# A change to a kernel

A Trainium2 kernel in Tile. Each change is traced through the code before it is run; then its result is given, and at the end why.

## The inputs

From the reference program:

~~~python
D_MODEL = 1024
BATCH = 1
SEQ = 1024
DEPTH = 1
MEM_LEN = 256
FOX_HEAD_DIM = 64
FOX_WIDTH = D_MODEL // 2
FOX_HEADS = FOX_WIDTH // FOX_HEAD_DIM
HGRN_KDIM = 128
HGRN_VDIM = 128
HGRN_WIDTH = D_MODEL - FOX_WIDTH
HGRN_HEADS = HGRN_WIDTH // HGRN_VDIM
IN_COLS = 3 * FOX_WIDTH + FOX_HEADS + 4 * HGRN_WIDTH
XATTN_HEADS = 4
XATTN_HEAD_DIM = D_MODEL // XATTN_HEADS
D_FF = 2816
CONV_WIDTH = 3
Q_BLOCK = 128
HGRN_CHUNK = 64
LN_EPS = 1e-5
RMS_EPS = 1e-6
ALPHA = (2.0 * DEPTH) ** 0.25
BETA = (8.0 * DEPTH) ** -0.25
kernel_name = 'hymba_fox_hgrn2_convffn_deepnorm'
_drawn_inputs = setup_inputs
def setup_inputs(seed: int = 0) -> dict:
    key = jax.random.key(seed)
    ks = jax.random.split(key, 24)
    f32 = jnp.float32
    nrm = lambda k, shp, s: jax.random.normal(k, shp, f32) * s
    d_is = D_MODEL ** -0.5
    col_scale = jnp.concatenate([
        jnp.ones((2 * FOX_WIDTH,), f32), jnp.full((FOX_WIDTH,), BETA, f32),
        jnp.ones((FOX_HEADS + 2 * HGRN_WIDTH,), f32), jnp.full((HGRN_WIDTH,), BETA, f32),
        jnp.ones((HGRN_WIDTH,), f32)])
    kv_scale = jnp.concatenate([jnp.ones((D_MODEL,), f32), jnp.full((D_MODEL,), BETA, f32)])
    return {
        'x': nrm(ks[0], (BATCH, SEQ, D_MODEL), 1.0),
        'mem': nrm(ks[1], (BATCH, MEM_LEN, D_MODEL), 1.0),
        'w_in': nrm(ks[2], (DEPTH, D_MODEL, IN_COLS), d_is) * col_scale,
        'b_fox_f': jax.random.uniform(ks[3], (DEPTH, FOX_HEADS), f32, 1.0, 4.0),
        'hgrn_lb_logits': nrm(ks[4], (DEPTH + 1, HGRN_WIDTH), 0.5),
        'hgrn_norm_g': 1.0 + nrm(ks[5], (DEPTH, HGRN_WIDTH), 0.02),
        'w_out': nrm(ks[6], (DEPTH, D_MODEL, D_MODEL), d_is * BETA),
        'ln1_g': 1.0 + nrm(ks[7], (DEPTH, D_MODEL), 0.02),
        'ln1_b': nrm(ks[8], (DEPTH, D_MODEL), 0.02),
        'xa_wq': nrm(ks[9], (DEPTH, D_MODEL, D_MODEL), d_is),
        'xa_wkv': nrm(ks[10], (DEPTH, D_MODEL, 2 * D_MODEL), d_is) * kv_scale,
        'xa_wo': nrm(ks[11], (DEPTH, D_MODEL, D_MODEL), d_is * BETA),
        'ln2_g': 1.0 + nrm(ks[12], (DEPTH, D_MODEL), 0.02),
        'ln2_b': nrm(ks[13], (DEPTH, D_MODEL), 0.02),
        'ffn_w_up': nrm(ks[14], (DEPTH, D_MODEL, 2 * D_FF), d_is),
        'ffn_conv_w': nrm(ks[15], (DEPTH, CONV_WIDTH, 2 * D_FF), CONV_WIDTH ** -0.5),
        'ffn_conv_b': nrm(ks[16], (DEPTH, 2 * D_FF), 0.02),
        'ffn_w_down': nrm(ks[17], (DEPTH, D_FF, D_MODEL), D_FF ** -0.5 * BETA),
        'ln3_g': 1.0 + nrm(ks[18], (DEPTH, D_MODEL), 0.02),
        'ln3_b': nrm(ks[19], (DEPTH, D_MODEL), 0.02),
    }
def setup_inputs(seed=0):
    import zlib
    import numpy as np
    out = dict(_drawn_inputs(seed))
    spreads = {}
    factors = {'hgrn_norm_g': 21.463,
     'ln1_g': 2.74,
     'ln1_b': 2.898,
     'ln2_g': 2.772,
     'ffn_conv_b': 6.77,
     'ln3_g': 8.447,
     'ln3_b': 8.259,
     'ln2_b': 6.306}
    for name, (base, spread) in spreads.items():
        noise = np.random.default_rng([zlib.crc32(name.encode()), seed]).standard_normal(out[name].shape)
        drawn = base * np.exp(spread * noise) if base else spread * noise
        out[name] = __import__('jax').numpy.asarray(drawn.astype(out[name].dtype))
    for name, factor in factors.items():
        out[name] = (out[name] * factor).astype(out[name].dtype)
    return out
~~~

## The kernel

This version passes the check below.

~~~python
import math
from contextlib import ExitStack
from itertools import chain, islice
import concourse.bass as bass
import concourse.tile as tile
from concourse import mybir
from concourse.masks import make_identity
from concourse._compat import with_exitstack
F32 = mybir.dt.float32
F32R = mybir.dt.float32r
U8 = mybir.dt.uint8
AF = mybir.ActivationFunctionType
ALU = mybir.AluOpType
P = 128
S = 1024
D = 1024
ALPHA = 2.0 ** 0.25
LN_EPS = 1e-5
RMS_EPS = 1e-6
FAR = 1e30
D_FF = 2816
NF = D_FF // P
NSLOT = 47
FOX_RING, LAST_RING = 10, 10
HP = 0
WT = [1.6, 2.6, 3.6, 4.6]
WRING = 4
KV1, KV2 = 2, 2
WO0 = -8.0
H0R, HR, FR, KR, XR = 1.8, 1.1, 1.25, 1.6, 1.5
PV = "t"
C_FQ, C_FK, C_FV, C_FF = 0, 512, 1024, 1536
C_HQ, C_HF, C_HI, C_HG = 1544, 2056, 2568, 3080
class Slots:
    def __init__(self, pool, n):
        self.pool = pool
        self.free_list = list(range(n))
        self.where = {}
        self.count = 0
    def get(self, shape, dtype=F32, name="t"):
        i = self.free_list.pop(0)
        self.count += 1
        t = self.pool.tile(shape, dtype, tag=f"slot{i}", name=f"{name}_{self.count}", bufs=1)
        self.where[id(t)] = (i, t)
        return t
    def reserve(self, n):
        sub = Slots(self.pool, 0)
        sub.free_list = [self.free_list.pop(0) for _ in range(n)]
        sub.count = 100000 + self.count * 100
        return sub
    def give_back(self, sub):
        assert not sub.where
        self.free_list += sub.free_list
    def put(self, *tiles):
        for t in tiles:
            i, _ = self.where.pop(id(t))
            self.free_list.append(i)
@with_exitstack
def hybrid_block(ctx: ExitStack, tc: tile.TileContext, x, mem, w_in, b_fox_f, lb_logits, norm_g, w_out,
                 ln1_g, ln1_b, xa_wq, xa_wkv, xa_wo, ln2_g, ln2_b, w_up, conv_w, conv_b, w_down,
                 ln3_g, ln3_b, out):
    nc = tc.nc
    x, mem, w_in, w_out = x[0], mem[0], w_in[0], w_out[0]
    xa_wq, xa_wkv, xa_wo = xa_wq[0], xa_wkv[0], xa_wo[0]
    w_up, conv_w, w_down, out = w_up[0], conv_w[0], w_down[0], out[0]
    const = ctx.enter_context(tc.tile_pool(name="const", bufs=1))
    rawp = ctx.enter_context(tc.tile_pool(name="rawp", bufs=3))
    slotp = ctx.enter_context(tc.tile_pool(name="slotp", bufs=1))
    small = ctx.enter_context(tc.tile_pool(name="small", bufs=4))
    psum = ctx.enter_context(tc.tile_pool(name="psum", bufs=2, space=bass.MemoryType.PSUM))
    dram = ctx.enter_context(tc.tile_pool(name="dram", bufs=1, space=bass.MemoryType.DRAM))
    slots = Slots(slotp, NSLOT)
    get, put = slots.get, slots.put
    wslots = slots.reserve(WRING)
    def bank(tag, shape=(P, 512)):
        if tag == "S" and shape[1] == 512:
            return bank(tag, (P, 1024))[:, :512]
        return psum.tile(list(shape), F32, tag=tag, name=f"ps_{tag}", bufs={"pj": 1, "t": 3, "S": 2}[tag])
    nc.scalar.preload_act_table_set("natural_log_exp_and_others")
    ident = const.tile([P, P], F32, name="ident")
    make_identity(nc, ident)
    tri = const.tile([P, P], F32, name="tri")
    nc.gpsimd.memset(tri, 0.0)
    nc.gpsimd.affine_select(tri, tri, [[-1, P]], ALU.is_ge, FAR, base=0, channel_multiplier=1)
    LEVELS = [64, 32, 16, 8, 4, 2, 1]
    lmask = const.tile([P, 8, 64], U8, name="lmask")
    mtmp = const.tile([P, P], F32, name="mtmp")
    for li, m in enumerate(LEVELS):
        nb = 64 // m
        v = mtmp[:, :64].rearrange("p (b r) -> p b r", r=m)
        nc.gpsimd.memset(mtmp, 1.0)
        nc.gpsimd.affine_select(v, v, [[-2 * m, nb], [0, m]], ALU.is_ge, 0.0, base=0, channel_multiplier=1)
        nc.gpsimd.affine_select(v, v, [[2 * m, nb], [0, m]], ALU.is_ge, 0.0, base=m - 1, channel_multiplier=-1)
        nc.vector.tensor_copy(lmask[:, li, :], mtmp[:, :64])
    imask = const.tile([P, P], U8, name="imask")
    nc.vector.tensor_copy(imask, ident)
    mhalf = const.tile([P, 4], F32, name="mhalf")
    nc.gpsimd.memset(mhalf, -0.5)
    def load_rows_T(dst, parts):
        rows = get([P, P], name="prow")
        n = 0
        for ap in parts:
            nc.gpsimd.dma_start(rows[n:n + ap.shape[0], :], ap)
            n += ap.shape[0]
        ps = bank("t")
        nc.tensor.transpose(ps[:, :n], rows[:n, :], ident[:n, :n])
        nc.vector.tensor_copy(dst, ps[:, :n])
        put(rows)
    x1_dram = dram.tile([S, D], F32, name="x1_dram")
    x2_dram = dram.tile([S, D], F32, name="x2_dram")
    c_dram = dram.tile([8, S], F32, name="c_dram")
    mix_dram = [dram.tile([D, 512], F32, name=f"mix{t}") for t in range(2)]
    att_dram = [dram.tile([D, 512], F32, name=f"att{t}") for t in range(2)]
    def mm(o, l, r, start, stop):
        nc.tensor.matmul(o, l, r, start=start, stop=stop)
    def mm3(o, lh, ll, rh, rl, start, stop):
        mm(o, lh, rh, start, False)
        mm(o, lh, rl, False, False)
        mm(o, ll, rh, False, stop)
    def split(src, h, l, lo="pool"):
        nc.scalar.copy(h, src)
        eng = nc.gpsimd if lo == "pool" else nc.vector
        eng.tensor_tensor(l, src, h.bitcast(F32), ALU.subtract)
    def load_w(ap, col, lo="pool"):
        raw = rawp.tile([P, 8, P], F32, tag="raw", name="raw")
        nc.sync.dma_start(raw, ap[:, col:col + P].rearrange("(k p) c -> p k c", p=P))
        h, l = wslots.get([P, 8, P], F32R, "wh"), wslots.get([P, 8, P], F32R, "wl")
        split(raw, h, l, lo)
        return h, l
    def load_rows(ap, row, lo="pool"):
        raw = rawp.tile([P, D], F32, tag="raw", name="raw")
        nc.sync.dma_start(raw, ap[row:row + P, :])
        h, l = get([P, D], F32R, "wh"), get([P, D], F32R, "wl")
        split(raw, h, l, lo)
        return h, l
    def new_xT():
        return [[[get([P, 2, 512], F32R, "xT") for _ in range(2)] for _ in range(4)] for _ in range(2)]
    def transpose_tile(nat, st, xT):
        half, c = divmod(st, 4)
        for q in range(2):
            ps = bank("t")
            for k in range(4):
                kk = 4 * q + k
                nc.tensor.transpose(ps[:, k * P:(k + 1) * P], nat[:, kk * P:(kk + 1) * P], ident)
            for j in range(2):
                h, l = xT[half][2 * q + j]
                src = ps[:, j * 256:(j + 1) * 256].rearrange("p (k s) -> p k s", k=2)
                cs = slice(c * P, (c + 1) * P)
                nc.scalar.copy(h[:, :, cs], src)
                nc.vector.tensor_tensor(l[:, :, cs], src, h[:, :, cs].bitcast(F32), ALU.subtract)
    def xk(xT, half, k):
        h, l = xT[half][k // 2]
        return h[:, k % 2, :], l[:, k % 2, :]
    def proj_half(w, xT, half, ps):
        wh, wl = w
        for k in range(8):
            rh, rl = xk(xT, half, k)
            mm3(ps, wh[:, k, :], wl[:, k, :], rh, rl, k == 0, k == 7)
    class Stream:
        def __init__(self, todo, ahead=1, lo="pool"):
            self.todo, self.ready, self.ahead, self.lo, self.hp = list(todo), [], ahead, lo, 0
        def load(self):
            if self.todo:
                ap, col = self.todo.pop(0)
                with tc.high_priority(offset=self.hp):
                    self.ready.append((col, load_w(ap, col, self.lo)))
                self.hp = HP
        def take(self, col, ahead=None):
            ahead = self.ahead if ahead is None else ahead
            while self.todo and len(self.ready) < 1 + ahead:
                self.load()
            c, w = self.ready.pop(0)
            assert c == col
            return w
    def proj(stream, col, xT, consume, tags=("pj", "pj")):
        wh, wl = w = stream.take(col)
        for half in range(2):
            ps = bank(tags[half])
            for k in range(8):
                rh, rl = xk(xT, half, k)
                mm3(ps, wh[:, k, :], wl[:, k, :], rh, rl, k == 0, k == 7)
                if k < 7:
                    yield 0.65
            consume(half, ps)
            yield 0.65
        wslots.put(*w)
    def interleave(main, filler, rate, due=0.0):
        for weight in main:
            due += rate * weight
            while due > 0.0:
                due -= next(filler, 1e9)
        for _ in filler:
            pass
    def run(steps):
        for _ in steps:
            pass
    def hs(half):
        return slice(half * 512, (half + 1) * 512)
    win = Stream([(w_in, c + h * P) for h in range(4) for c in (C_HF, C_HQ, C_HG)]
                 + [(w_in, c + p * P) for p in range(4) for c in (C_FV, C_FQ, C_FK)])
    win.load()
    xT = new_xT()
    for st in range(8):
        xt = get([P, D], name="x")
        (nc.sync if st % 2 == 0 else nc.scalar).dma_start(xt, x[st * P:(st + 1) * P, :])
        transpose_tile(xt, st, xT)
        put(xt)
    par = const.tile([P, 12], F32, name="par")
    cw = const.tile([P, 3, 2 * NF], F32, name="cw")
    cb = const.tile([P, 2 * NF], F32, name="cb")
    bff = const.tile([8, 1], F32, name="bff")
    with nc.allow_non_contiguous_dma(reason="eight gate biases"):
        nc.gpsimd.dma_start(bff, b_fox_f.rearrange("o h -> h o"))
    load_rows_T(par, [lb_logits[0].rearrange("(h p) -> h p", p=P), lb_logits[1].rearrange("(h p) -> h p", p=P),
                      norm_g[0].rearrange("(h p) -> h p", p=P)])
    lbr = par[:, 0:8].rearrange("p (r h) -> p r h", r=2)
    gn = par[:, 8:12]
    lb = const.tile([P, 4], F32, name="lb")
    oml = const.tile([P, 4], F32, name="oml")
    lmx = const.tile([P, 4], F32, name="lmx")
    le = const.tile([P, 2, 4], F32, name="le")
    nc.vector.tensor_tensor(lmx, lbr[:, 0], lbr[:, 1], ALU.max)
    nc.vector.tensor_tensor(le[:, 0], lbr[:, 0], lmx, ALU.subtract)
    nc.vector.tensor_tensor(le[:, 1], lbr[:, 1], lmx, ALU.subtract)
    nc.scalar.activation(le, le, AF.Exp)
    nc.vector.tensor_tensor(lmx, le[:, 0], le[:, 1], ALU.add)
    nc.vector.reciprocal(lmx, lmx)
    nc.vector.tensor_tensor(lb, le[:, 0], lmx, ALU.mult)
    nc.vector.tensor_scalar(oml, lb, -1.0, 1.0, ALU.mult, ALU.add)
    nc.vector.tensor_scalar(lb, lb, 1e-19, None, ALU.max)
    def log_sig_parts(z, L):
        nc.scalar.activation(L, z, AF.Abs)
        nc.scalar.activation(L, L, AF.Exp, scale=-1.0)
        nc.scalar.activation(L, L, AF.Ln, bias=1.0)
    hv = []
    def hgrn_proj(h, tags=("pj", "pj")):
        z = get([P, S], name="z")
        yield from proj(win, C_HF + h * P, xT, lambda half, ps: nc.scalar.copy(z[:, hs(half)], ps), tags)
        L = get([P, S], name="L")
        lf = get([P, S], name="lf")
        log_sig_parts(z, L)
        nc.vector.scalar_tensor_tensor(lf, z, 0.0, L, ALU.min, ALU.subtract)
        nc.scalar.activation(lf, lf, AF.Exp)
        nc.scalar.activation(lf, lf, AF.Ln, scale=oml[:, h:h + 1], bias=lb[:, h:h + 1])
        k = z
        nc.vector.scalar_tensor_tensor(k, z, 0.0, L, ALU.max, ALU.add)
        nc.scalar.activation(k, k, AF.Exp, scale=-1.0)
        put(L)
        cum = get([P, 8, P], name="cum")
        nc.vector.tensor_tensor_scan(cum.rearrange("p c s -> p (c s)"), creset.rearrange("p c s -> p (c s)"), lf, 0.0,
                                     ALU.mult, ALU.add)
        put(lf)
        q = get([P, S], name="q")
        yield from proj(win, C_HQ + h * P, xT,
                        lambda half, ps: nc.scalar.activation(q[:, hs(half)], ps, AF.Copy, scale=oml[:, h:h + 1]), tags)
        G = get([P, S], name="G")
        yield from proj(win, C_HG + h * P, xT, lambda half, ps: nc.scalar.copy(G[:, hs(half)], ps), tags)
        L = get([P, S], name="L")
        log_sig_parts(G, L)
        nc.vector.scalar_tensor_tensor(L, G, 0.0, L, ALU.min, ALU.subtract)
        nc.scalar.activation(L, L, AF.Exp)
        nc.vector.scalar_tensor_tensor(G, G, gn[:, h:h + 1], L, ALU.mult, ALU.mult)
        put(L)
        heads[h] = k, cum, q, G
    heads = {}
    def hgrn_main(h):
        k, cum, q, G = heads.pop(h)
        cumf = cum.rearrange("p c s -> p (c s)")
        qe = get([P, 8, P], name="qe")
        nc.scalar.activation(qe, cum, AF.Exp)
        nc.vector.tensor_tensor(qe, qe, q.rearrange("p (c s) -> p c s", c=8), ALU.mult)
        ST = get([P, 8, P], name="ST")
        nc.gpsimd.memset(ST, 0.0)
        for li, m in enumerate(LEVELS):
            nb = S // (2 * m)
            X = get([P, S], name="X")
            Xv = X.rearrange("p (b t m) -> p b t m", t=2, m=m)
            cv = cumf.rearrange("p (b t m) -> p b t m", t=2, m=m)
            kv_ = k.rearrange("p (b t m) -> p b t m", t=2, m=m)
            qv = q.rearrange("p (b t m) -> p b t m", t=2, m=m)
            mid = cv[:, :, 0, m - 1:m].to_broadcast([P, nb, m])
            nc.vector.tensor_tensor(Xv[:, :, 1, :], cv[:, :, 1, :], mid, ALU.subtract)
            if m > 1:
                nc.vector.tensor_tensor(Xv[:, :, 0, :], mid, cv[:, :, 0, :], ALU.subtract)
                nc.scalar.activation(X, X, AF.Exp)
                nc.vector.tensor_tensor(Xv[:, :, 0, :], Xv[:, :, 0, :], kv_[:, :, 0, :], ALU.mult)
            else:
                nc.scalar.activation(Xv[:, :, 1, :], Xv[:, :, 1, :], AF.Exp)
            nc.vector.tensor_tensor(Xv[:, :, 1, :], Xv[:, :, 1, :], qv[:, :, 1, :], ALU.mult)
            lhs = X if m > 1 else k
            ps = bank("t")
            nbc = 64 // m
            for c in range(8):
                mm(ps[:, c * 64:(c + 1) * 64].rearrange("p (b m) -> p b m", m=m), lhs[:, c * P:(c + 1) * P],
                   Xv[:, c * nbc:(c + 1) * nbc, 1, :], True, True)
                yield 3.0 / 8
            dst = ST.rearrange("p c (b t m) -> p c b t m", t=2, m=m)
            nc.vector.copy_predicated(
                dst[:, :, :, 1, :],
                lmask[:, li, :].rearrange("p (b m) -> p b m", m=m).unsqueeze(1).to_broadcast([P, 8, nbc, m]),
                ps.rearrange("p (c b m) -> p c b m", c=8, m=m))
            put(X)
        ps = bank("S", (P, 1024))
        for c in range(8):
            mm(ps[:, c * P:(c + 1) * P], k[:, c * P:(c + 1) * P], q[:, c * P:(c + 1) * P], True, True)
        nc.vector.copy_predicated(ST, imask[:, None, :].to_broadcast([P, 8, P]),
                                  ps.rearrange("p (c t) -> p c t", c=8))
        put(q)
        yield 2.0
        kd = get([P, 8, P], name="kd")
        nc.vector.tensor_tensor(kd, cum[:, :, P - 1:P].to_broadcast([P, 8, P]), cum, ALU.subtract)
        nc.scalar.activation(kd, kd, AF.Exp)
        nc.vector.tensor_tensor(kd, kd, k.rearrange("p (c s) -> p c s", c=8), ALU.mult)
        el = small.tile([P, 8], F32, tag="el", name="el", bufs=2)
        nc.scalar.activation(el, cum[:, :, P - 1], AF.Exp)
        kdT = get([P, 8, P], name="kdT")
        for b in range(2):
            ps = bank("t")
            for c in range(4):
                nc.tensor.transpose(ps[:, c * P:(c + 1) * P], kd[:, 4 * b + c, :], ident)
            nc.scalar.copy(kdT[:, 4 * b:4 * b + 4, :].rearrange("p c s -> p (c s)"), ps)
        put(kd)
        state = get([P, 8, P], name="state")
        for b in range(2):
            ps = bank("S", (P, 1024))
            for c in range(4 * b, min(4 * b + 4, 7)):
                mm(ps[:, (c % 4) * P:(c % 4 + 1) * P], kdT[:, c, :], hv[h][:, c, :], True, True)
            for c in range(4 * b, min(4 * b + 4, 7)):
                src = ps[:, (c % 4) * P:(c % 4 + 1) * P]
                if c == 0:
                    nc.vector.tensor_copy(state[:, 1, :], src)
                else:
                    nc.vector.scalar_tensor_tensor(state[:, c + 1, :], state[:, c, :], el[:, c:c + 1], src,
                                                   ALU.mult, ALU.add)
        put(kdT, k, cum)
        yield 4.0
        for b in range(2):
            ps = bank("S", (P, 1024))
            on = get([P, 2, 4, P], name="on")
            ss = small.tile([P, 4], F32, tag="ss", name="ss")
            for c in range(4):
                cc = 4 * b + c
                o = ps[:, c * P:(c + 1) * P]
                mm(o, ST[:, cc, :], hv[h][:, cc, :], True, cc == 0)
                if cc:
                    mm(o, qe[:, cc, :], state[:, cc, :], False, True)
                nc.scalar.activation(on[:, 0, c, :], o, AF.Square, accum_out=ss[:, c:c + 1])
            rs = small.tile([P, 4], F32, tag="rs", name="rs")
            nc.gpsimd.tensor_scalar(rs, ss, 1.0 / P, RMS_EPS, ALU.mult, ALU.add)
            nc.gpsimd.tensor_tensor(rs, rs, mhalf, ALU.pow)
            nc.vector.tensor_tensor(on[:, 1], ps[:, :512].rearrange("p (c v) -> p c v", c=4),
                                    rs.unsqueeze(2).to_broadcast([P, 4, P]), ALU.mult)
            pt = bank("t")
            for c in range(4):
                nc.tensor.transpose(pt[:, c * P:(c + 1) * P], on[:, 1, c, :], ident)
            om = on[:, 0].rearrange("p c s -> p (c s)")
            nc.vector.tensor_tensor(om, pt, G[:, hs(b)], ALU.mult)
            nc.sync.dma_start(mix_dram[b][(4 + h) * P:(5 + h) * P, :], om)
            put(on)
            yield 2.5
        put(ST, qe, state, G, hv[h])
    creset = get([P, 8, P], F32, name="creset")
    nc.gpsimd.memset(creset, 1.0)
    nc.gpsimd.memset(creset[:, :, 0:1], 0.0)
    def forget_gates():
        wff = rawp.tile([P, 8, 8], F32, tag="wff", name="wff", bufs=1)
        with nc.allow_non_contiguous_dma(reason="eight gate columns"):
            nc.gpsimd.dma_start(wff, w_in[:, C_FF:C_FF + 8].rearrange("(k p) c -> p k c", p=P))
        wf = get([P, 8, P], F32R, "wf")
        nc.vector.memset(wf.bitcast(F32), 0.0)
        nc.scalar.copy(wf[:, :, 0:8], wff)
        nc.vector.tensor_tensor(wf[:, :, 32:40], wff, wf[:, :, 0:8].bitcast(F32), ALU.subtract)
        ff = get([8, S], name="ff")
        fe = get([8, S], name="fe")
        for half in range(2):
            ps = bank("pj")
            for k in range(8):
                rh, rl = xk(xT, half, k)
                mm(ps, wf[:, k, :], rh, k == 0, False)
                mm(ps, wf[:, k, :], rl, False, k == 7)
            nc.scalar.copy(fe[:, hs(half)], ps[32:40, :])
            nc.vector.scalar_tensor_tensor(ff[:, hs(half)], ps[0:8, :], bff, fe[:, hs(half)], ALU.add, ALU.add)
            yield 3.5
        put(wf)
        fu = get([8, S], name="fu")
        fl = get([8, S], name="fl")
        nc.scalar.activation(fe, ff, AF.Abs)
        nc.scalar.activation(fe, fe, AF.Exp, scale=-1.0)
        nc.vector.tensor_scalar(fu, fe, 1.0, None, ALU.add)
        nc.scalar.activation(fl, fu, AF.Ln)
        nc.vector.scalar_tensor_tensor(fe, fu, -1.0, fe, ALU.add, ALU.subtract)
        nc.scalar.activation(fu, fl, AF.Exp, scale=-1.0)
        nc.vector.tensor_tensor(fe, fe, fu, ALU.mult)
        nc.vector.tensor_tensor(fl, fl, fe, ALU.subtract)
        nc.vector.scalar_tensor_tensor(fl, ff, 0.0, fl, ALU.min, ALU.subtract)
        nc.vector.memset(fe, -1.0)
        nc.vector.memset(fu, 1.0)
        nc.vector.tensor_tensor_scan(fe, fu, fl, 0.0, ALU.mult, ALU.add)
        nc.gpsimd.dma_start(c_dram, fe)
        put(ff, fe, fu, fl)
    def hgrn_values():
        hv.extend(get([P, 8, P], name="hv") for _ in range(4))
        wv = []
        for kq in range(4):
            raws = []
            for k in (2 * kq, 2 * kq + 1):
                raw = rawp.tile([P, 512], F32, tag="raw", name="raw")
                nc.sync.dma_start(raw, w_in[k * P:(k + 1) * P, C_HI:C_HI + 512])
                t = get([P, 2, 512], F32R, "wv")
                split(raw, t[:, 0], t[:, 1])
                wv.append(t)
        for st in range(8):
            half, c = divmod(st, 4)
            ps = bank("S" if st % 2 else "pj")
            for k in range(8):
                lh, ll = xk(xT, half, k)
                cs = slice(c * P, (c + 1) * P)
                mm3(ps, lh[:, cs], ll[:, cs], wv[k][:, 0], wv[k][:, 1], k == 0, k == 7)
            for h in range(4):
                nc.scalar.copy(hv[h][:, st, :], ps[:, h * P:(h + 1) * P])
            yield 5.2
        put(*wv)
    half_rows = [slice(0, 64), slice(64, 128)]
    def decay(head):
        t = slots.get([P, S], name="cbc")
        nc.sync.dma_start(t, c_dram[head:head + 1, :].to_broadcast([P, S]))
        return t
    def fox_proj(p):
        vT = get([P, S], name="vT")
        yield from proj(win, C_FV + p * P, xT, lambda half, ps: nc.scalar.copy(vT[:, hs(half)], ps))
        V = [get([P, 8, P], F32R, "V") for _ in range(2)]
        for b in range(2):
            ps = bank("t")
            for c in range(4):
                st = 4 * b + c
                nc.tensor.transpose(ps[:, c * P:(c + 1) * P], vT[:, st * P:(st + 1) * P], ident)
            pv = ps.rearrange("p (c e) -> p c e", c=4)
            for j in range(2):
                vh = V[j][:, 4 * b:4 * b + 4, 64 * j:64 * j + 64]
                vl = V[j][:, 4 * b:4 * b + 4, 64 - 64 * j:128 - 64 * j]
                nc.scalar.copy(vh, pv[:, :, 64 * j:64 * j + 64])
                nc.vector.tensor_tensor(vl, pv[:, :, 64 * j:64 * j + 64], vh.bitcast(F32), ALU.subtract)
        put(vT)
        Q = [get([P, S], F32R, "Q") for _ in range(2)]
        def take_q(half, ps):
            for j in range(2):
                me, ot = half_rows[j], half_rows[1 - j]
                nc.scalar.activation(Q[j][me, hs(half)], ps[me, :], AF.Copy, scale=-0.125)
                nc.vector.scalar_tensor_tensor(Q[j][ot, hs(half)], ps[me, :], -0.125,
                                               Q[j][me, hs(half)].bitcast(F32), ALU.mult, ALU.subtract)
        yield from proj(win, C_FQ + p * P, xT, take_q)
        cbc = [decay(2 * p)] + ([decay(2 * p + 1)] if p == 3 else [])
        KH = [get([P, S], F32R, "KH") for _ in range(2)]
        KL = [get([P, S], F32R, "KL") for _ in range(2)]
        def take_k(half, ps):
            for j in range(2):
                me, ot = half_rows[j], half_rows[1 - j]
                cs = hs(half)
                nc.scalar.copy(KH[j][me, cs], ps[me, :])
                nc.vector.tensor_tensor(KL[j][me, cs], ps[me, :], KH[j][me, cs].bitcast(F32), ALU.subtract)
                nc.sync.dma_start(KH[j][ot, cs].bitcast(F32), KH[j][me, cs].bitcast(F32))
                nc.sync.dma_start(KL[j][ot, cs].bitcast(F32), KL[j][me, cs].bitcast(F32))
        yield from proj(win, C_FK + p * P, xT, take_k)
        pairs[p] = V, Q, KH, KL, cbc
    pairs = {}
    def fox_attend(p, by_head=True):
        V, Q, KH, KL, cbc = pairs.pop(p)
        om = slots.get([P, S], name="om")
        ring = slots.reserve(FOX_RING if by_head else LAST_RING)
        get, put = ring.get, ring.put
        def attend(j, jq, cbc):
            me, ot = half_rows[j], half_rows[1 - j]
            pr = []
            for i in (2 * jq, 2 * jq + 1):
                n = (i + 1) * P
                ps = bank("S", (P, 1024))
                for o in range(0, n, 512):
                    w = max(256, min(512, n - o))
                    lhs = Q[j][:, i * P:(i + 1) * P]
                    mm(ps[:, o:o + w], lhs, KH[j][:, o:o + w], True, False)
                    mm(ps[:, o:o + w], lhs, KL[j][:, o:o + w], False, True)
                pt = get([P, S], name="p")
                mx = small.tile([P, 4], F32, tag="mx", name="mx")
                dg = slice(i * P, n)
                cdg = small.tile([P, P], F32, tag="cdg", name="cdg", bufs=2)
                nc.gpsimd.tensor_tensor(cdg, cbc[:, dg], tri, ALU.add)
                nc.vector.tensor_tensor_reduce(pt[:, dg], ps[:, dg], cdg, 1.0, 3e38,
                                               ALU.add, ALU.min, mx[:, 0:1])
                m = mx[:, 0:1]
                if i:
                    nc.vector.tensor_tensor_reduce(pt[:, :i * P], ps[:, :i * P], cbc[:, :i * P], 1.0, m,
                                                   ALU.add, ALU.min, mx[:, 1:2])
                    m = mx[:, 1:2]
                nc.scalar.activation(pt[:, :n], pt[:, :n], AF.Exp, scale=-1.0, bias=m, accum_out=mx[:, 3:4])
                rs = small.tile([P, 1], F32, tag="rs1", name="rs1")
                nc.vector.reciprocal(rs, mx[:, 3:4])
                nc.vector.tensor_scalar(pt[:, :n], pt[:, :n], rs, None, ALU.mult)
                if i % 2 == 0:
                    nc.gpsimd.memset(pt[:, n:n + P], 0.0)
                pr.append(pt)
            PT = []
            for kk in range(jq + 1):
                tp = bank("t")
                for kt in range(2):
                    for a in range(2):
                        c = 2 * kk + kt
                        nc.tensor.transpose(tp[:, (2 * kt + a) * P:(2 * kt + a + 1) * P],
                                            pr[a][:, c * P:(c + 1) * P], ident)
                t = get([P, 2, 512], F32R, "PT")
                nc.scalar.copy(t[:, 0], tp)
                nc.vector.tensor_tensor(t[:, 1], tp, t[:, 0].bitcast(F32), ALU.subtract)
                PT.append(t)
            put(*pr)
            po = bank(PV)
            for kt in range(2 * jq + 2):
                for hl in range(2):
                    mm(po[:, :256], V[j][:, kt, :], PT[kt // 2][:, hl, (kt % 2) * 256:(kt % 2) * 256 + 256],
                       kt == 0 and hl == 0, kt == 2 * jq + 1 and hl == 1)
            put(*PT)
            qs = slice(jq * 256, jq * 256 + 256)
            nc.scalar.copy(om[me, qs], po[ot, :256])
            nc.vector.tensor_tensor(om[me, qs], po[me, :256], om[me, qs], ALU.add)
        if by_head:
            for j in range(2):
                for jq in range(4):
                    attend(j, jq, cbc[j])
                    if jq == 1 and j == 0:
                        cbc.append(decay(2 * p + 1))
                    yield WT[jq]
                slots.put(cbc[j], Q[j], KH[j], KL[j], V[j])
            for t in range(2):
                nc.sync.dma_start(mix_dram[t][p * P:(p + 1) * P, :], om[:, hs(t)])
        else:
            for jq in range(4):
                for j in range(2):
                    attend(j, jq, cbc[j])
                    yield WT[jq]
                if jq % 2:
                    nc.sync.dma_start(mix_dram[jq // 2][p * P:(p + 1) * P, :], om[:, hs(jq // 2)])
            slots.put(*cbc, *Q, *KH, *KL, *V)
        slots.give_back(ring)
        slots.put(om)
    wxa = Stream([(xa_wkv, c * P) for c in range(16)] + [(xa_wq, c * P) for c in range(8)])
    KT, VM, wout, wo = [], [], [], []
    def memory_kv():
        mT = [[get([P, 4, 256], F32R, "mT") for _ in range(2)] for _ in range(2)]
        for mt, mn in enumerate(mems):
            for q in range(2):
                ps = bank("t")
                for k in range(4):
                    nc.tensor.transpose(ps[:, k * P:(k + 1) * P], mn[:, (4 * q + k) * P:(4 * q + k + 1) * P], ident)
                src = ps.rearrange("p (k s) -> p k s", k=4)
                h, l = (t[:, :, mt * P:(mt + 1) * P] for t in mT[q])
                nc.scalar.copy(h, src)
                nc.vector.tensor_tensor(l, src, h.bitcast(F32), ALU.subtract)
            put(mn)
            yield 1.0
        KT.extend([get([P, 4, 256], F32R, "KT") for _ in range(2)] for _ in range(2))
        VM.extend([get([P, 2, 512], F32R, "VM") for _ in range(2)] for _ in range(2))
        for c in range(16):
            wh, wl = wxa.take(c * P)
            ps = bank("S" if c % 2 and c >= KV1 else "pj")
            for k in range(8):
                mm3(ps[:, :256], wh[:, k, :], wl[:, k, :], mT[k // 4][0][:, k % 4, :], mT[k // 4][1][:, k % 4, :],
                    k == 0, k == 7)
            wslots.put(wh, wl)
            q, r = divmod(c % 8, 4)
            if c < 8:
                h, l = KT[q][0][:, r, :], KT[q][1][:, r, :]
                nc.scalar.copy(h, ps[:, :256])
                nc.vector.tensor_tensor(l, ps[:, :256], h.bitcast(F32), ALU.subtract)
            else:
                vt = small.tile([P, 256], F32, tag="vt", name="vt", bufs=2)
                nc.scalar.copy(vt, ps[:, :256])
                tp = bank("t")
                for mt in range(2):
                    nc.tensor.transpose(tp[:, mt * P:(mt + 1) * P], vt[:, mt * P:(mt + 1) * P], ident)
                src = tp[:, :256].rearrange("p (m c) -> p m c", m=2)
                h, l = (t[:, :, r * P:(r + 1) * P] for t in VM[q])
                nc.scalar.copy(h, src)
                nc.vector.tensor_tensor(l, src, h.bitcast(F32), ALU.subtract)
            yield 2.8
        put(*[t for p in mT for t in p])
    def out_rows(weight, w, n=8):
        for _ in range(n):
            w.append(load_rows(weight, len(w) * P, "dve"))
    def drop(xTh):
        for pair in xTh:
            put(*pair)
    run(hgrn_proj(0, ("pj", "S")))
    interleave(hgrn_main(0), chain(forget_gates(), hgrn_values(), hgrn_proj(1)), H0R)
    for h in range(1, 4):
        interleave(hgrn_main(h), hgrn_proj(h + 1) if h < 3 else fox_proj(0), HR)
    put(creset)
    for p in range(3):
        interleave(fox_attend(p), fox_proj(p + 1), FR)
    drop(xT[0])
    drop(xT[1])
    mems = [get([P, D], name="mem") for _ in range(2)]
    for mt in range(2):
        nc.sync.dma_start(mems[mt], mem[mt * P:(mt + 1) * P, :])
    kv = memory_kv()
    interleave(fox_attend(3, by_head=False), islice(kv, KV1 + 2), KR)
    for i, _ in enumerate(kv):
        if len(wout) < 8 and i % KV2 == 0:
            out_rows(w_out, wout, 1)
    out_rows(w_out, wout, 8 - len(wout))
    def load_gb(g, b):
        gt, bt = get([P, D], name="g"), get([P, D], name="b")
        nc.scalar.dma_start(gt, g.to_broadcast([P, D]))
        nc.scalar.dma_start(bt, b.to_broadcast([P, D]))
        return gt, bt
    def layer_norm(y, g, b, scale="dve", add="dve"):
        st = small.tile([P, 2, 6], F32, tag="bn", name="bn")
        mv = small.tile([P, 4], F32, tag="mv", name="mv")
        for j in range(2):
            nc.vector.bn_stats(st[:, j, :], y[:, hs(j)])
        nc.vector.bn_aggr(mv[:, 0:2], st)
        nc.gpsimd.tensor_scalar(mv[:, 2:3], mv[:, 1:2], LN_EPS, None, ALU.add)
        nc.gpsimd.tensor_tensor(mv[:, 2:3], mv[:, 2:3], mhalf[:, 0:1], ALU.pow)
        if scale == "act":
            nc.vector.scalar_tensor_tensor(mv[:, 3:4], mv[:, 0:1], -1.0, mv[:, 2:3], ALU.mult, ALU.mult)
            nc.scalar.activation(y, y, AF.Identity, scale=mv[:, 2:3], bias=mv[:, 3:4])
        else:
            nc.vector.tensor_scalar(y, y, mv[:, 0:1], mv[:, 2:3], ALU.subtract, ALU.mult)
        nc.vector.tensor_tensor(y, y, g, ALU.mult)
        (nc.gpsimd if add == "pool" else nc.vector).tensor_tensor(y, y, b, ALU.add)
    def natural_proj(src, w, residual, g, b, store, xo):
        gb = load_gb(g, b)
        kept = []
        def prep(st):
            half, c = divmod(st, 4)
            h, l = get([P, 8, P], F32R, "mh"), get([P, 8, P], F32R, "ml")
            m = get([P, 8, P], name="m")
            nc.sync.dma_start(m, src[half].rearrange("(k p) s -> p k s", p=P)[:, :, c * P:(c + 1) * P])
            split(m, h, l, "dve")
            put(m)
            y = get([P, D], name="y")
            nc.sync.dma_start(y, residual[st * P:(st + 1) * P, :])
            return h, l, y
        def new_half():
            return [[get([P, 2, 512], F32R, "xT") for _ in range(2)] for _ in range(4)]
        nxt = prep(0)
        for st in range(8):
            h, l, y = nxt
            ps = bank("S", (P, 1024))
            for n in range(2):
                for k in range(8):
                    mm3(ps[:, hs(n)], h[:, k, :], l[:, k, :], w[k][0][:, hs(n)], w[k][1][:, hs(n)], k == 0, k == 7)
                nc.vector.scalar_tensor_tensor(y[:, hs(n)], y[:, hs(n)], ALPHA, ps[:, hs(n)], ALU.mult, ALU.add)
                if n == 0:
                    yield 5.2
            put(h, l)
            if st < 7:
                nxt = prep(st + 1)
            layer_norm(y, *gb)
            nc.scalar.dma_start(store[st * P:(st + 1) * P, :], y)
            kept.append((st, y))
            yield 5.2
            if st == 1:
                xo[0] = new_half()
            if st == 7:
                put(*[t for p in w for t in p])
                put(*gb)
                xo[1] = new_half()
            if st in (1, 2, 3, 7):
                for i, yt in kept:
                    transpose_tile(yt, i, xo)
                    put(yt)
                kept.clear()
    xT = [None, None]
    run(natural_proj(mix_dram, wout, x, ln1_g, ln1_b, x1_dram, xT))
    def xa_proj(h):
        qt = [[get([P, S], F32R, "q") for _ in range(2)] for _ in range(2)]
        ws = [wxa.take((2 * h + j) * P, 1 - j) for j in range(2)]
        for half in range(2):
            for j in range(2):
                ps = bank("pj")
                proj_half(ws[j], xT, half, ps)
                qh, ql = (t[:, hs(half)] for t in qt[j])
                nc.scalar.activation(qh, ps, AF.Copy, scale=-1.0 / 16)
                nc.vector.scalar_tensor_tensor(ql, ps, -1.0 / 16, qh.bitcast(F32), ALU.mult, ALU.subtract)
                qts[h] = qt
                if half:
                    wslots.put(*ws[j])
                yield 5.2
    qts = {}
    def xa_attend(h, quarters=range(4)):
        qt = qts[h]
        for jq in quarters:
            ps = bank("S", (P, 1024))
            lg = ps[:, :512].rearrange("p (a m) -> p a m", a=2)
            for a in range(2):
                qs = slice((2 * jq + a) * P, (2 * jq + a + 1) * P)
                for j in range(2):
                    c = 2 * h + j
                    mm3(lg[:, a, :], qt[j][0][:, qs], qt[j][1][:, qs], KT[c // 4][0][:, c % 4, :],
                        KT[c // 4][1][:, c % 4, :], j == 0, j == 1)
            mx = small.tile([P, 8], F32, tag="mx2", name="mx2")
            nc.vector.tensor_reduce(mx[:, 2:4], lg, mybir.AxisListType.X, ALU.min)
            pt = get([P, 2, 256], name="p")
            for a in range(2):
                nc.scalar.activation(pt[:, a, :], lg[:, a, :], AF.Exp, scale=-1.0, bias=mx[:, 2 + a:3 + a],
                                     accum_out=mx[:, 4 + a:5 + a])
            nc.vector.reciprocal(mx[:, 6:8], mx[:, 4:6])
            for a in range(2):
                nc.vector.tensor_scalar(pt[:, a, :], pt[:, a, :], mx[:, 6 + a:7 + a], None, ALU.mult)
            tp = bank("t")
            for mt in range(2):
                for a in range(2):
                    nc.tensor.transpose(tp[:, (2 * mt + a) * P:(2 * mt + a + 1) * P],
                                        pt[:, a, mt * P:(mt + 1) * P], ident)
            put(pt)
            t = get([P, 2, 512], F32R, "PT")
            nc.scalar.copy(t[:, 0], tp)
            nc.vector.tensor_tensor(t[:, 1], tp, t[:, 0].bitcast(F32), ALU.subtract)
            po = bank(PV)
            for j in range(2):
                c = 2 * h + j
                cs = slice((c % 4) * P, (c % 4 + 1) * P)
                for mt in range(2):
                    ms = slice(mt * 256, mt * 256 + 256)
                    mm3(po[:, j * 256:(j + 1) * 256], VM[c // 4][0][:, mt, cs], VM[c // 4][1][:, mt, cs],
                        t[:, 0, ms], t[:, 1, ms], mt == 0, mt == 1)
            put(t)
            qs = slice((2 * jq % 4) * P, (2 * jq % 4) * P + 256)
            if jq % 2 == 0:
                om = get([P, 2, 512], name="om")
            nc.scalar.copy(om[:, :, qs], po.rearrange("p (j q) -> p j q", j=2))
            if jq % 2:
                nc.sync.dma_start(att_dram[jq // 2][2 * h * P:(2 * h + 2) * P, :].rearrange("(j p) s -> p j s", p=P), om)
                put(om)
            yield 3.6
        if jq == 3:
            put(*[t for p in qt for t in p])
    run(xa_proj(0))
    interleave(xa_attend(0), xa_proj(1), XR)
    rest = xa_proj(3)
    interleave(xa_attend(1), chain(xa_proj(2), islice(rest, 2)), XR)
    drop(xT[0])
    out_rows(xa_wo, wo, 4)
    interleave(chain(xa_attend(2, (0, 1)), xa_attend(3, (0, 1))), rest, 0.75)
    drop(xT[1])
    out_rows(xa_wo, wo, 4)
    xT2 = [None, None]
    ln2 = natural_proj(att_dram, wo, x1_dram, ln2_g, ln2_b, x2_dram, xT2)
    interleave(chain(xa_attend(2, (2, 3)), xa_attend(3, (2, 3))), islice(ln2, 4), 1.0, WO0)
    for t in KT + VM:
        put(*t)
    run(ln2)
    xT = xT2
    rw = lambda ap: ap.rearrange("(c p) -> c p", p=P)
    load_rows_T(cw[:, 0:2, :].rearrange("p j c -> p (j c)"), [rw(conv_w[0]), rw(conv_w[1])])
    load_rows_T(cw[:, 2, :], [rw(conv_w[2])])
    load_rows_T(cb, [rw(conv_b[0])])
    acc = [get([P, D], name="acc") for _ in range(8)]
    def up_chunk(col, f):
        w = wup.take(col)
        ps = bank("S", (P, 1024))
        for half in range(2):
            proj_half(w, xT, half, ps[:, hs(half)])
        wslots.put(*w)
        y = get([P, S], name="u")
        nc.scalar.activation(y, ps, AF.Identity, scale=cw[:, 2, f:f + 1], bias=cb[:, f:f + 1])
        nc.vector.scalar_tensor_tensor(y[:, 1:], ps[:, :S - 1], cw[:, 1, f:f + 1], y[:, 1:], ALU.mult, ALU.add)
        nc.vector.scalar_tensor_tensor(y[:, 2:], ps[:, :S - 2], cw[:, 0, f:f + 1], y[:, 2:], ALU.mult, ALU.add)
        return y
    wup = Stream([(w_up, j * D_FF + f * P) for f in range(NF) for j in range(2)])
    sizes = [2] * 9 + [4]
    for gi, G in enumerate(sizes):
        g0 = sum(sizes[:gi])
        hid, wd = [], []
        for f in range(g0, g0 + G):
            ya = up_chunk(f * P, f)
            yg = up_chunk(D_FF + f * P, NF + f)
            nc.scalar.activation(yg, yg, AF.Silu)
            nc.vector.tensor_tensor(ya, ya, yg, ALU.mult)
            put(yg)
            h, l = get([P, S], F32R, "hh"), get([P, S], F32R, "hl")
            split(ya, h, l, "dve")
            put(ya)
            hid.append((h, l))
            wd.append(load_rows(w_down, f * P))
        last = gi == len(sizes) - 1
        if last:
            put(*[t for a in xT for b in a for t in b])
            gb = load_gb(ln3_g, ln3_b)
        for st in range(8):
            ss = slice(st * P, (st + 1) * P)
            a_ = acc[st]
            if g0 == 0:
                xr = get([P, D], name="xr")
                nc.sync.dma_start(xr, x2_dram[ss, :])
            for n, tag in ((0, "pj" if st % 2 else "t"), (1, "t")):
                ps = bank(tag)
                for i in range(G):
                    mm3(ps, hid[i][0][:, ss], hid[i][1][:, ss], wd[i][0][:, hs(n)], wd[i][1][:, hs(n)],
                        i == 0, i == G - 1)
                if g0 == 0:
                    nc.vector.scalar_tensor_tensor(a_[:, hs(n)], xr[:, hs(n)], ALPHA, ps, ALU.mult, ALU.add)
                else:
                    nc.vector.tensor_tensor(a_[:, hs(n)], a_[:, hs(n)], ps, ALU.add)
            if g0 == 0:
                put(xr)
            if last:
                layer_norm(a_, *gb, scale="act", add="pool" if st < 6 else "dve")
                nc.sync.dma_start(out[ss, :], a_)
        put(*[t for p in hid + wd for t in p])
_INS = ['x', 'mem', 'w_in', 'b_fox_f', 'hgrn_lb_logits', 'hgrn_norm_g', 'w_out', 'ln1_g', 'ln1_b',
        'xa_wq', 'xa_wkv', 'xa_wo', 'ln2_g', 'ln2_b', 'ffn_w_up', 'ffn_conv_w', 'ffn_conv_b',
        'ffn_w_down', 'ln3_g', 'ln3_b']
_OUTS = [((1, 1024, 1024), 'float32')]
def kernel(**inputs):
    import numpy as _np
    import concourse.bacc as _bacc
    import concourse.tile as _tile
    from concourse import mybir as _mybir
    from concourse.bass_utils import run_bass_kernel_spmd as _run
    nc = _bacc.Bacc("TRN2", target_bir_lowering=False, num_devices=1)
    arrays, args = {}, []
    for name in _INS:
        a = _np.ascontiguousarray(inputs[name])
        arrays[f"in_{name}_dram"] = a
        args.append(nc.dram_tensor(f"in_{name}_dram", a.shape, _mybir.dt.from_np(a.dtype), kind="ExternalInput").ap())
    for i, (shape, dtype) in enumerate(_OUTS):
        dt = _mybir.dt.from_np(_np.dtype(dtype))
        args.append(nc.dram_tensor(f"out_{i}_dram", shape, dt, kind="ExternalOutput").ap())
    with _tile.TileContext(nc, schedule_with_timeline_sim=True) as tc:
        hybrid_block(tc, *args)
    r = _run(nc, [arrays], core_ids=[0])
    return r.results[0]["out_0_dram"]
~~~

## The check

Each version is built for the chip and then run in the instruction-level simulator with its race detector on. The run must end, and the outputs must be finite and agree with the reference within bounds. A version can fail by a data race, a semaphore race, a deadlock, NaN or inf, wrong values, a read of memory that it has not written, or a refusal by the build. The simulator fills memory that was never written with NaN and refuses most reads of bytes that still belong to an earlier tile. Tile gives a tile its slot at its first write; tiles of one tag take their slots in the order in which the code first writes them, while other ready work may be reordered; a deadlock over slots is found when the kernel is built.

## Change 1, to the kernel above

~~~diff
--- before.py
+++ after.py
@@ -82,7 +82,7 @@
     tri = const.tile([P, P], F32, name="tri")
     nc.gpsimd.memset(tri, 0.0)
     nc.gpsimd.affine_select(tri, tri, [[-1, P]], ALU.is_ge, FAR, base=0, channel_multiplier=1)
-    LEVELS = [64, 32, 16, 8, 4, 2, 1]
+    LEVELS = [64, 32, 16, 8, 4, 2]
     lmask = const.tile([P, 8, 64], U8, name="lmask")
     mtmp = const.tile([P, P], F32, name="mtmp")
     for li, m in enumerate(LEVELS):
@@ -92,8 +92,13 @@
         nc.gpsimd.affine_select(v, v, [[-2 * m, nb], [0, m]], ALU.is_ge, 0.0, base=0, channel_multiplier=1)
         nc.gpsimd.affine_select(v, v, [[2 * m, nb], [0, m]], ALU.is_ge, 0.0, base=m - 1, channel_multiplier=-1)
         nc.vector.tensor_copy(lmask[:, li, :], mtmp[:, :64])
-    imask = const.tile([P, P], U8, name="imask")
-    nc.vector.tensor_copy(imask, ident)
+    pmask = const.tile([P, P], U8, name="pmask")
+    v = mtmp.rearrange("p (b r) -> p b r", r=2)
+    nc.gpsimd.memset(mtmp, 1.0)
+    nc.gpsimd.affine_select(v, v, [[-2, 64], [0, 2]], ALU.is_ge, 0.0, base=0, channel_multiplier=1)
+    nc.gpsimd.affine_select(v, v, [[2, 64], [0, 2]], ALU.is_ge, 0.0, base=1, channel_multiplier=-1)
+    nc.gpsimd.affine_select(mtmp, mtmp, [[1, P]], ALU.is_ge, 0.0, base=0, channel_multiplier=-1)
+    nc.vector.tensor_copy(pmask, mtmp)
     mhalf = const.tile([P, 4], F32, name="mhalf")
     nc.gpsimd.memset(mhalf, -0.5)
     def load_rows_T(dst, parts):
@@ -198,11 +203,12 @@
         return slice(half * 512, (half + 1) * 512)
     win = Stream([(w_in, c + h * P) for h in range(4) for c in (C_HF, C_HQ, C_HG)]
                  + [(w_in, c + p * P) for p in range(4) for c in (C_FV, C_FQ, C_FK)])
-    win.load()
     xT = new_xT()
     for st in range(8):
         xt = get([P, D], name="x")
-        (nc.sync if st % 2 == 0 else nc.scalar).dma_start(xt, x[st * P:(st + 1) * P, :])
+        nc.sync.dma_start(xt, x[st * P:(st + 1) * P, :])
+        if st == 0:
+            win.load()
         transpose_tile(xt, st, xT)
         put(xt)
     par = const.tile([P, 12], F32, name="par")
@@ -280,18 +286,14 @@
             qv = q.rearrange("p (b t m) -> p b t m", t=2, m=m)
             mid = cv[:, :, 0, m - 1:m].to_broadcast([P, nb, m])
             nc.vector.tensor_tensor(Xv[:, :, 1, :], cv[:, :, 1, :], mid, ALU.subtract)
-            if m > 1:
-                nc.vector.tensor_tensor(Xv[:, :, 0, :], mid, cv[:, :, 0, :], ALU.subtract)
-                nc.scalar.activation(X, X, AF.Exp)
-                nc.vector.tensor_tensor(Xv[:, :, 0, :], Xv[:, :, 0, :], kv_[:, :, 0, :], ALU.mult)
-            else:
-                nc.scalar.activation(Xv[:, :, 1, :], Xv[:, :, 1, :], AF.Exp)
+            nc.vector.tensor_tensor(Xv[:, :, 0, :], mid, cv[:, :, 0, :], ALU.subtract)
+            nc.scalar.activation(X, X, AF.Exp)
+            nc.vector.tensor_tensor(Xv[:, :, 0, :], Xv[:, :, 0, :], kv_[:, :, 0, :], ALU.mult)
             nc.vector.tensor_tensor(Xv[:, :, 1, :], Xv[:, :, 1, :], qv[:, :, 1, :], ALU.mult)
-            lhs = X if m > 1 else k
             ps = bank("t")
             nbc = 64 // m
             for c in range(8):
-                mm(ps[:, c * 64:(c + 1) * 64].rearrange("p (b m) -> p b m", m=m), lhs[:, c * P:(c + 1) * P],
+                mm(ps[:, c * 64:(c + 1) * 64].rearrange("p (b m) -> p b m", m=m), X[:, c * P:(c + 1) * P],
                    Xv[:, c * nbc:(c + 1) * nbc, 1, :], True, True)
                 yield 3.0 / 8
             dst = ST.rearrange("p c (b t m) -> p c b t m", t=2, m=m)
@@ -300,17 +302,26 @@
                 lmask[:, li, :].rearrange("p (b m) -> p b m", m=m).unsqueeze(1).to_broadcast([P, 8, nbc, m]),
                 ps.rearrange("p (c b m) -> p c b m", c=8, m=m))
             put(X)
-        ps = bank("S", (P, 1024))
-        for c in range(8):
-            mm(ps[:, c * P:(c + 1) * P], k[:, c * P:(c + 1) * P], q[:, c * P:(c + 1) * P], True, True)
-        nc.vector.copy_predicated(ST, imask[:, None, :].to_broadcast([P, 8, P]),
-                                  ps.rearrange("p (c t) -> p c t", c=8))
-        put(q)
-        yield 2.0
         kd = get([P, 8, P], name="kd")
         nc.vector.tensor_tensor(kd, cum[:, :, P - 1:P].to_broadcast([P, 8, P]), cum, ALU.subtract)
         nc.scalar.activation(kd, kd, AF.Exp)
         nc.vector.tensor_tensor(kd, kd, k.rearrange("p (c s) -> p c s", c=8), ALU.mult)
+        X = get([P, S], name="X")
+        xd, xr = X[:, 0:512], X[:, 512:1024]
+        even, odd = slice(0, None, 2), slice(1, None, 2)
+        nc.vector.tensor_tensor(xd, cumf[:, odd], cumf[:, even], ALU.subtract)
+        nc.scalar.activation(xd, xd, AF.Exp)
+        nc.vector.reciprocal(xr, xd)
+        nc.vector.tensor_tensor(q[:, odd], q[:, odd], xd, ALU.mult)
+        nc.vector.tensor_tensor(k[:, odd], k[:, odd], xr, ALU.mult)
+        put(X)
+        ps = bank("S", (P, 1024))
+        for c in range(8):
+            mm(ps[:, c * P:(c + 1) * P], k[:, c * P:(c + 1) * P], q[:, c * P:(c + 1) * P], True, True)
+        nc.vector.copy_predicated(ST, pmask[:, None, :].to_broadcast([P, 8, P]),
+                                  ps.rearrange("p (c t) -> p c t", c=8))
+        put(q)
+        yield 2.0
         el = small.tile([P, 8], F32, tag="el", name="el", bufs=2)
         nc.scalar.activation(el, cum[:, :, P - 1], AF.Exp)
         kdT = get([P, 8, P], name="kdT")
~~~

### Trace

1. Hunks in order.
   - `LEVELS` loses its 1, so `lmask` gets six planes.
   - `imask` is replaced by `pmask`, [P, P] U8, built in `mtmp`.
   - `win.load()` moves after the first `x` DMA, and all eight `x` DMAs go to `nc.sync`.
   - In the level loop the `m > 1` branches go, and the left operand is always `X`.
   - In `hgrn_main`, `kd` moves ahead of the diagonal matmuls. A new `X` holds `xd` and `xr`, odd columns of `q` and `k` are rescaled in place, and the copy into `ST` uses `pmask`.

2. `pmask`. With partition s and column t = 2b + r, the first select keeps s >= 2b, the second s <= 2b+1, the third t >= s. What remains is the diagonal plus (s even, t = s+1). The six levels m = 64..2 cover every other causal pair, and `lmask[:, li, :]` is read only for li 0..5, all written. `pmask` is written whole before its read. `v` is rebound after the loop that used it. This part is complete.

3. Load order. Does `Stream.take` still find its first weight? `win.load()` runs at st == 0 and appends to `ready`; the first `take(C_HF)` comes in `hgrn_proj(0)`, after all eight trips. The three `raw` buffers and four `wslots` are used in the same order as before. Closed by `assert c == col` with an unchanged `todo` order.

4. Algebra. `cumf` restarts only at s = 0 of each 128-chunk, which is even, so odd minus even is the log forget gate of the odd position. The product for (even, odd) is k·q·exp(lf); for (odd, odd) the factors `xr` and `xd` cancel; for (even, even) nothing changes. Those are the removed level and diagonal. Does `reciprocal` overflow? The gate is oml·sigmoid + lb, with lb a softmax of two logits of spread 0.5, so xd stays around 0.1 or more. Values are finite.

5. In-place changes. `kd` reads `k` before `k[:, odd]` is rewritten, in code order, and Tile orders that write after the read. `qe` and all levels read the old `q` and `k` earlier. After the diagonal matmuls nothing reads `k` or `q` before their `put`. VectorE operands are all SBUF fp32 on 128 partitions, and the stepped slices have 512 elements on both sides. Nothing wrong here.

6. Slot count. The peak in `hgrn_main` is now k, cum, q, G, qe, ST, kd, X = 8. With `xT` 16, `creset` 1, `hv` 4 and `wv` 8 that makes 37 of the 47 − 4 = 43. For h = 3, 16 + 1 + 1 + 8 + 9 from `fox_proj` = 35. `free_list.pop(0)` does not run dry.

7. The removed level also removes eight yields of 3.0/8. `interleave(hgrn_main(0), chain(forget_gates(), hgrn_values(), hgrn_proj(1)), H0R)` advances the filler by those weights, and `hgrn_main(0)` reads `hv[0]`, which the filler writes. Is the filler still far enough ahead?
   - Filler costs, cumulative: `forget_gates` 3.5, 7.0; then `hgrn_values` st0 12.2, st1 17.4, st2 22.6, st3 27.8, st4 33.0, st5 38.2, st6 43.4, st7 48.6.
   - Rule: `while due > 0.0: due -= next(filler, 1e9)`, so steps run until the consumed cost reaches 1.8 × the main weight.

8. Before the change: seven levels × 3.0 + 2.0 = 23, times 1.8 = 41.4. After st5 consumption is 38.2 < 41.4, so st6 runs (43.4) and the loop stops. Chunks 0..6 of every `hv` tile are written, exactly what `for c in range(4 * b, min(4 * b + 4, 7))` reads in the state loop. After `yield 4.0` the total is 48.6, above 43.4, so st7 runs before the output reads chunk 7.

9. After the change: six levels × 3.0 + 2.0 = 20, times 1.8 = 36.0. Consumption is 33.0 after st4, so st5 runs, reaching 38.2, and the loop stops. The state loop follows that same `yield 2.0`. With b = 1, c takes 4, 5, 6, and `mm(..., kdT[:, c, :], hv[h][:, c, :], True, True)` at c = 6 reads `hv[0][:, 6, :]`. The only writer, `nc.scalar.copy(hv[h][:, st, :], ...)` with st = 6, is issued only after the later `yield 4.0` (24 × 1.8 = 43.2 > 38.2). In code order the read precedes the write, so Tile records a write-after-read dependence and cannot make the matmul wait for the value. The margin is 2.2, so float rounding does not alter it.

10. What lies in those bytes? Slots pop in order: 0–3 reserved, `xT` 4–19, the eight `x` tiles 20–27, `prow` 28, `creset` 29, z 30, L 31, lf 32, cum 33, q 34, G 35, second L 36, qe 37, ST 38, first level X 39, `wf` 40, `ff` 41, `fe` 42, second X 43, `fu` 44, `fl` 45. The third filler step, reached at the eleventh main yield (7.425 > 7.0), then takes `hv[0]` = slot 46. That slot was never used, so chunk 6 was never written and holds the simulator's NaN. Chunks 0..5 are written by then, so the tile does own its slot.

11. Later reads: after `yield 4.0` st6 is written. The output pass b = 0 reads chunks 0..3; after `yield 2.5`, 26.5 × 1.8 = 47.7 > 43.4 brings st7 before b = 1 reads chunks 4..7. Heads 1..3 start after `interleave` drains the filler, so only head 0, chunk 6 is affected.

12. Weighing: masks, algebra, slots and loads hold. The unwritten read in step 9 follows from code order and so occurs on every schedule; NaN spreading through `state[:, 7, :]` to the output would be its consequence. The forecast is a failure by the state matmul of head 0 reading a chunk of `hv[0]` that nothing has written.

Verdict before the run: it reads memory that it has not written, or goes out of bounds (chance of passing: 3 in 100).

### Result

The version read memory that it had not written, or went out of bounds.

~~~text
RuntimeError: Attempt to read data for sbuf tensor hv_43_622 (id: 75) accessed memory that's uninitialized
~~~

## Trying a fix

Step 9 found it: `hv_43_622` is `hv[0]`, the 43rd main-list `get`, whose chunk 6 the state matmul reads unwritten. The filler must issue st6 before the state loop. Weighting six levels' yields 3.5 / 8 restores 21 + 2 = 23, hence 41.4; raising `H0R` would mend head 0 only.

~~~diff
--- before.py
+++ after.py
@@ -296,5 +296,5 @@
                 mm(ps[:, c * 64:(c + 1) * 64].rearrange("p (b m) -> p b m", m=m), X[:, c * P:(c + 1) * P],
                    Xv[:, c * nbc:(c + 1) * nbc, 1, :], True, True)
-                yield 3.0 / 8
+                yield 3.5 / 8
             dst = ST.rearrange("p c (b t m) -> p c b t m", t=2, m=m)
             nc.vector.copy_predicated(
~~~

Before the state loop 41.4 exceeds 38.2, so st6 is issued; 48.6 then exceeds 43.4, so st7 follows before the output. Margins are 3.2 and 5.2. `hv[0]` is taken at the ninth main yield, still in the second level, and the peak stays 37 of 43 slots. What remains is a hidden fault in the rescaled pair columns or their rounding; the trace's algebra and write order speak against it. Chance of passing: 91 in 100.

The patched version passed the check.

The pass bears out the cause: with 3.5 / 8 the totals at the later yields return to their values before the change, and st6 is issued before the state loop. The patch cures the fault: the copy of chunk 6 now precedes the state matmul in code order, so Tile makes the matmul wait for it, which is the dependence that the value needs. "would mend head 0 only" suggests a shortfall, yet step 11 shows that only head 0 was at fault. "the peak stays 37" holds for `hgrn_main` alone. The chip remains untested.

## Why change 1 failed

Tile's dependences follow code order, so a read issued before its write cannot wait for it. Before the change, only pacing protected the state matmul: `interleave` ran st6 because 41.4 exceeded 38.2, and no assert guarded it. The message names the tile, not the column; chunk 6 comes from the arithmetic. A chip (not run) would feed leftover bytes into `state[:, 7, :]`, giving wrong values.

The trace in hindsight. Steps 7 to 9 decided it. Recounted, 41.4, 43.4, 43.2 and 47.7 hold, as do 37 and 35 slots in step 6. Step 10's slot 46 also holds, and the allocation count of 43 agrees with `hv_43_622`. The result settles that the read is met as unwritten memory. The patched version, which differs only in the yield's weight, settles in the simulator that masks, the rescaling by `xd` and `xr`, and the load order pass. Step 12's NaN in the output was not run, as the simulator stopped at the read.

To carry over. When a change removes or reweights yields in a generator that paces a filler, recompute rate times weight at each read of a tile the filler writes, and check that the writing step is issued first.
